# A change to a kernel

A Trainium2 kernel in Tile. Each change is traced through the code before it is run; then its result is given, and at the end why.

## The inputs

From the reference program:

~~~python
D_MODEL = 1024
BATCH = 1
SEQ = 1024
DEPTH = 2
N_A_LAYERS = DEPTH // 2
N_B_LAYERS = DEPTH - N_A_LAYERS
HEAD_DIM = 64
MIX_WIDTH = D_MODEL
MEM_HEADS = 4
MEM_WIDTH = MEM_HEADS * HEAD_DIM
N_MEM = 256
LRU_WIDTH = MIX_WIDTH - MEM_WIDTH
LRU_BLOCKS = 6
LRU_BLOCK = LRU_WIDTH // LRU_BLOCKS
CONV_WIDTH = 4
LRU_C = 8.0
SWA_Q_HEADS = (MIX_WIDTH - MEM_WIDTH) // HEAD_DIM
SWA_KV_HEADS = 4
SWA_GROUP = SWA_Q_HEADS // SWA_KV_HEADS
KV_WIDTH = SWA_KV_HEADS * HEAD_DIM
WINDOW = 128
BLOCK = 128
ROPE_DIM = HEAD_DIM // 4
ROPE_THETA = 500000.0
D_FF = -(-8 * D_MODEL // (3 * 256)) * 256
A_IN_WIDTH = 2 * LRU_WIDTH + MEM_WIDTH
B_IN_WIDTH = SWA_Q_HEADS * HEAD_DIM + MEM_WIDTH
EPS = 1e-6
NEG_INF = -1e30
kernel_name = "hybrid_rglru_swa_sink_yoco"
_drawn_inputs = setup_inputs
def setup_inputs(seed: int = 0) -> dict:
    key = jax.random.key(seed)
    ks = jax.random.split(key, 24)
    def nrm(k, shape, scale):
        return jax.random.normal(k, shape, dtype=jnp.float32) * scale
    def gain(k, shape):
        return 1.0 + 0.05 * jax.random.normal(k, shape, dtype=jnp.float32)
    u = jax.random.uniform(ks[14], (N_A_LAYERS, LRU_WIDTH), dtype=jnp.float32,
                           minval=0.81, maxval=0.998)
    a0 = jnp.sqrt(u)
    lru_lambda = jnp.log(a0) - jnp.log1p(-a0)
    return {
        "x": nrm(ks[0], (BATCH, SEQ, D_MODEL), 1.0),
        "mem": nrm(ks[1], (BATCH, N_MEM, D_MODEL), 1.0),
        "norm_mix_pre": gain(ks[2], (DEPTH, D_MODEL)),
        "norm_mix_post": gain(ks[3], (DEPTH, D_MODEL)),
        "norm_ffn_pre": gain(ks[4], (DEPTH, D_MODEL)),
        "norm_ffn_post": gain(ks[5], (DEPTH, D_MODEL)),
        "mem_norm": gain(ks[6], (D_MODEL,)),
        "w_mem_kv": nrm(ks[7], (DEPTH, D_MODEL, 2 * MEM_WIDTH), D_MODEL ** -0.5),
        "w_in_a": nrm(ks[8], (N_A_LAYERS, D_MODEL, A_IN_WIDTH), D_MODEL ** -0.5),
        "conv_w": nrm(ks[9], (N_A_LAYERS, CONV_WIDTH, LRU_WIDTH), CONV_WIDTH ** -0.5),
        "conv_b": nrm(ks[10], (N_A_LAYERS, LRU_WIDTH), 0.02),
        "w_gate_r": nrm(ks[11], (N_A_LAYERS, LRU_BLOCKS, LRU_BLOCK, LRU_BLOCK), LRU_BLOCK ** -0.5),
        "b_gate_r": nrm(ks[12], (N_A_LAYERS, LRU_WIDTH), 0.02),
        "w_gate_i": nrm(ks[13], (N_A_LAYERS, LRU_BLOCKS, LRU_BLOCK, LRU_BLOCK), LRU_BLOCK ** -0.5),
        "b_gate_i": nrm(ks[15], (N_A_LAYERS, LRU_WIDTH), 0.02),
        "lru_lambda": lru_lambda,
        "norm_kv": gain(ks[16], (D_MODEL,)),
        "w_kv_shared": nrm(ks[17], (D_MODEL, 2 * KV_WIDTH), D_MODEL ** -0.5),
        "w_in_b": nrm(ks[18], (N_B_LAYERS, D_MODEL, B_IN_WIDTH), D_MODEL ** -0.5),
        "sinks": nrm(ks[19], (N_B_LAYERS, SWA_Q_HEADS), 1.0),
        "w_out": nrm(ks[20], (DEPTH, MIX_WIDTH, D_MODEL), MIX_WIDTH ** -0.5),
        "w_ffn_in": nrm(ks[21], (DEPTH, D_MODEL, 2 * D_FF), D_MODEL ** -0.5),
        "w_ffn_out": nrm(ks[22], (DEPTH, D_FF, D_MODEL), D_FF ** -0.5),
    }
def setup_inputs(seed=0):
    import zlib
    import numpy as np
    out = dict(_drawn_inputs(seed))
    spreads = {}
    factors = {'mem_norm': 2.816, 'b_gate_r': 8.0, 'b_gate_i': 7.689, 'sinks': 18.023, 'norm_kv': 7.444}
    for name, (base, spread) in spreads.items():
        noise = np.random.default_rng([zlib.crc32(name.encode()), seed]).standard_normal(out[name].shape)
        drawn = base * np.exp(spread * noise) if base else spread * noise
        out[name] = __import__('jax').numpy.asarray(drawn.astype(out[name].dtype))
    for name, factor in factors.items():
        out[name] = (out[name] * factor).astype(out[name].dtype)
    return out
~~~

## The kernel

This version passes the check below. Parts that the changes do not touch are left out, as marked.

~~~python
from contextlib import ExitStack
import concourse.bass as bass
import concourse.tile as tile
from concourse import mybir
from concourse.masks import make_identity
F32 = mybir.dt.float32
F32R = mybir.dt.float32r
AF = mybir.ActivationFunctionType
ALU = mybir.AluOpType
AX = mybir.AxisListType
P = 128
D = 1024
T = 1024
H = 512
KT = D // P
NM = 256
FF = 2816
NFB = FF // P
NL = 6
EPS = 1e-6
NEG = -8e30
G_MEM, G_MIX_PRE, G_MIX_POST, G_FFN_PRE, G_FFN_POST, G_KV = 0, 8, 24, 40, 56, 72
C_CONV, C_CONVB, C_BR, C_BI, C_LAM, C_SINK = 80, 104, 110, 116, 122, 128
NC_COLS = 140
KSPLIT = 4
PLACED = 48
WARM, MEM_LATE, UNITS_A = 11, 2, ((0, 1, 0), (2, 0, 0))
A_PLACES, F_PLACES, END_PLACES = (72, 84), (10, 20, 100, 110), (30, 48)
PACED_FROM, PACED = 5, 22
W0_PLACE, IN_PLACES = 36, [120 + 10 * k for k in range(8)]
LATE_ORDER = [0, 1, 2, 3, 6, 7, 4, 5]
SPARE = [[("qs", "qs"), ("pb", "pb")], [("pb", "pb"), ("ph", "ph")]]
MIX_TAIL, OUT_LAG, MIX_PLACES = 2, 27, (10, 20, 108, 118)
QUOTA, MEM_UNITS = ([0] * 8 + [1] * 4, [1] * 6 + [2] * 6), (2, 5, 8, 12)
WEIGHT_LEAD, EVICT_LEAD, NORM_LEAD = 1000, 300, 300
NEXT_WEIGHTS = ([("wb", NL), ("wb", NL + 1), ("wk", 0), ("wk", 1), ("wv", 0), ("wv", 1)] +
                [("wb", j) for j in range(NL)] + [("wo", m) for m in range(KT)])
OPEN_LEAD = 150
POST_STEPS = range(4, 20, 2)
LATE_PRODUCTS, LAST_STEPS = (2, 5, 3), range(36, 132, 12)
OUT_PARTS = {1: (0, 0), 2: (1, 0), 3: (1, 0), 4: (1, 1), 5: (1, 1), 6: (0, 0), 7: (0, 1)}
NO_SYNC = mybir.DependencyInfo(mybir.DependencyClass.NoSync, mybir.DependencyReason.DATA)
SHUF = list(range(8, 16)) + list(range(0, 8)) + list(range(16, 32))
class Trunk:
    def __init__(self, ctx, tc, a):
        self.tc, self.nc, self.a = tc, tc.nc, a
        self.n = 0
        pool = lambda name, **kw: ctx.enter_context(tc.tile_pool(name=name, **kw))
        self.cp = pool("consts", bufs=1)
        self.ap = pool("act", bufs=16)
        self.fp = pool("acc", bufs=16)
        self.sp = pool("stat", bufs=1)
        self.dp = pool("dram", bufs=1, space=bass.MemoryType.DRAM)
        self.stack = None
        self.marks, self.mms, self.parted = [], [], {}
    def phase(self, name, psum, *pools):
        if self.stack is not None:
            self.stack.close()
        self.stack = ExitStack()
        self.pend, self.outs, self.chain, self.where = [], [], None, {}
        pool = lambda nme, **kw: self.stack.enter_context(
            self.tc.tile_pool(name=f"{nme}_{name}", bufs=1, reuse_waits="tile", **kw))
        for i, tags in enumerate(pools):
            p = pool(f"p{i}")
            self.where.update({tag: (p, n) for tag, n in tags.items()})
        self.ps = {k: (pool(k, space=bass.MemoryType.PSUM), n) for k, n in psum.items()}
    def tile(self, pool, bufs, tag, shape, dt):
        self.n += 1
        return pool.tile(list(shape), dt, tag=tag, bufs=bufs, name=f"{tag}_{self.n}")
    def psum(self, tag, shape=(P, H)):
        return self.tile(*self.ps[tag], tag, shape, F32)
    def t(self, tag, shape=(P, H), dt=F32):
        pool, n = self.where[tag] if tag in self.where else self.where["rest"]
        return self.tile(pool, n, tag, shape, dt)
    def acc_tile(self):
        return self.tile(self.fp, 16, "acc", (P, H), F32)
    def act_tile(self):
        return self.tile(self.ap, 16, "ah", (P, H), F32R), self.tile(self.ap, 16, "al", (P, H), F32R)
    def split(self, hi, lo, src, eng=None):
        self.cast = self.nc.scalar.copy(hi, src)
        return (eng or self.nc.vector).tensor_tensor(lo, src, hi.bitcast(F32), op=ALU.subtract)
    def table(self, *args, **kw):
        ins = self.nc.scalar.activation(*args, **kw)
        if self.chain is not None:
            self.tc.add_manual_dep(ins.ins, self.chain.ins.name, NO_SYNC, reason="activation table order")
        self.chain = ins
    def col(self, c):
        return self.cst[:, c:c + 1]
    def load(self, src, tag="ld", shape=(P, H)):
        w = src.shape[-1]
        x = self.t(tag, shape)
        self.nc.sync.dma_start(x[:, :w], src)
        return x[:, :w]
    def attend(self, unit=None):
        if unit is not None:
            self.pend.append(unit())
        while len(self.pend) > (unit is not None):
            self.outs.append(self.pend.pop(0)())
    def weight(self, src, gain=None, k=KT, tags=("wh", "wl"), eng=None):
        with self.tc.high_priority(offset=WEIGHT_LEAD):
            return self.load_weight(src, gain, k, tags, eng)
    def load_weight(self, src, gain=None, k=KT, tags=("wh", "wl"), eng=None):
        nc = self.nc
        m = D // k
        raw = self.t("wraw", (P, k, m))
        nc.sync.dma_start(raw, src)
        if gain is not None:
            nc.gpsimd.tensor_tensor(raw, raw, self.cst[:, gain:gain + k].unsqueeze(2).broadcast_to([P, k, m]),
                                    op=ALU.mult)
        wh, wl = (self.t(tag, (P, k, m), F32R) for tag in tags)
        self.split(wh, wl, raw, eng)
        return wh, wl
    def first_weight(self, src, w=None):
        raw = self.t("wraw", (P, KT, P))
        if w is None:
            whole = [self.t(tag, (P, KT, P), F32R) for tag in ("wh", "wl")]
            w = [[x[:, 4 * i:4 * i + 4] for x in whole] for i in range(2)]
        def piece(k0, k1):
            self.nc.sync.dma_start(raw[:, k0:k1], src[:, k0:k1])
            self.split(*(x[:, k0 % 4:k1 - k0 + k0 % 4] for x in w[k0 // 4]), raw[:, k0:k1])
        return w, piece
    def spare(self, i):
        return [[self.quad(self.t(tag, dt=F32R)) for tag in tags] for tags in SPARE[i]]
    def warm(self):
        out = self.psum("oo")
        for _ in range(WARM):
            self.nc.tensor.matmul(out[:, :P], self.ident, self.ident, start=True, stop=True)
    def proj(self, w, act, n, out=None, ks=None):
        nc = self.nc
        if out is None:
            out = self.psum("mm")
        ks = range(KT) if ks is None else ks
        ks = list(ks)
        for i, k in enumerate(ks):
            ah, al = act[n][k]
            wh, wl = (x[:, k % 4] for x in w[k // 4]) if isinstance(w, list) else (x[:, k] for x in w)
            self.mms += [nc.tensor.matmul(out, wh, al, start=i == 0, stop=False),
                         nc.tensor.matmul(out, wh, ah, start=False, stop=False),
                         nc.tensor.matmul(out, wl, ah, start=False, stop=i == len(ks) - 1)]
        return out
    def next_source(self, key):
        name, j = key
        if name == "wv":
            return self.a["wv"][:, 4 * j:4 * j + 4], G_KV + 4 * j, 4
        src = self.a[name][1, j] if name == "wo" else self.a[name][j]
        return src, {"wb": G_MIX_PRE + 8, "wk": G_KV}.get(name), KT
    def split_load(self, key, i):
        src, gain, k = self.next_source(key)
        raw = self.acc_tile().rearrange("p (k c) -> p k c", k=k // 2)
        self.after(self.nc.sync.dma_start(raw, src[:, i * k // 2:(i + 1) * k // 2]), self.evicted)
        return key, i, raw
    def split_store(self, key, i, raw):
# ... lines 153 to 158 left out
        if i == 0:
            self.parted[key] = self.dp.tile([2, P, D], F32, name=f"parted_{key[0]}{key[1]}")
        flat = raw.rearrange("p k c -> p (k c)")
        halves = [self.tile(self.fp, 16, "acc", (P, H), F32R) for _ in range(2)]
        self.after(nc.scalar.copy(halves[0], flat), self.evicted)
        nc.vector.tensor_tensor(halves[1], flat, halves[0].bitcast(F32), op=ALU.subtract)
        for x, d in zip(halves, (0, 1)):
            nc.sync.dma_start(self.parted[key][d, :, i * H:i * H + H], x.bitcast(F32))
    def keep(self, key, w):
        self.parted[key] = self.dp.tile([2, P, D], F32, name=f"kept_{key[0]}{key[1]}")
        for x, d in zip(w, self.parted[key]):
            self.nc.sync.dma_start(d.rearrange("p (k c) -> p k c", k=x.shape[1]), x.bitcast(F32))
    def fetch(self, key, k=KT):
        with self.tc.high_priority(offset=WEIGHT_LEAD):
            w = [self.t(tag, (P, k, D // k), F32R) for tag in ("wh", "wl")]
            for x, d in zip(w, self.parted[key]):
                self.nc.sync.dma_start(x.bitcast(F32), d.rearrange("p (k c) -> p k c", k=k))
        return tuple(w)
    def fetch_quads(self, key, prev):
        w = []
        for i in range(2):
            w.append([self.quad(x) for x in self.act_tile()])
            for x, d in zip(w[i], self.parted[key]):
                self.after(self.nc.sync.dma_start(x.bitcast(F32), self.quad(d[:, i * H:i * H + H])), prev)
        return w
    def sumsq(self, s, src, first, w=H, tag="sq", eng=None):
        nc = self.nc
        if first:
            nc.scalar.activation(s, src, AF.Square)
        else:
            q = self.t(tag)
            nc.scalar.activation(q[:, :w], src, AF.Square)
            (eng or nc.vector).tensor_tensor(s, s, q[:, :w], op=ALU.add)
    def sums(self, tiles, who, tags=(), w=H):
        seen = set()
        def take(m, x, q=None):
            i = int(who[m])
            eng, s = tiles[i]
            if i not in seen:
                seen.add(i)
                return self.nc.scalar.activation(s, x, AF.Square)
            if q is None:
                q = self.t(tags[m % len(tags)])[:, :w]
            self.square = self.nc.scalar.activation(q, x, AF.Square)
            self.summed = eng.tensor_tensor(s, s, q, op=ALU.add)
        return take
    def rcol(self, s, tag, w=H):
# ... lines 206 to 213 left out
        rc = self.tile(self.sp, 1, f"rc{tag}", (P, nb), F32)
        self.mean = nc.vector.tensor_scalar(rc, st[:, :nb], 1.0 / D, EPS, op0=ALU.mult, op1=ALU.add)
        self.pow = nc.gpsimd.tensor_tensor(rc, rc, self.mhalf[:, :nb], op=ALU.pow)
        return rc
    def spread(self, rc, rs=None):
        nc = self.nc
        nb = rc.shape[-1]
        br = self.psum("oo")
        self.marks.append([nc.tensor.matmul(br[:, j * P:(j + 1) * P], rc[:, j:j + 1].broadcast_to([P, P]), self.ident,
                                            start=True, stop=True) for j in range(nb)])
        if rs is None:
            return br
        nc.scalar.copy(rs, br[:, :nb * P])
        return rs
    def rstd(self, s, tag, own=None, w=H, copy=True):
        with self.tc.high_priority(offset=NORM_LEAD):
            rc = self.rcol(s, tag, w)
            if not copy:
                return rc, self.spread(rc)
            rs = self.t(own, (P, w)) if own else self.tile(self.sp, 1, f"rs{tag}", (P, w), F32)
            return rc, self.spread(rc, rs)
    def constants(self):
        nc, cp = self.nc, self.cp
        self.cst = cp.tile([P, NC_COLS], F32, name="cst")
        with self.tc.high_priority(offset=2 * WEIGHT_LEAD):
            nc.sync.dma_start(self.cst, self.a["cst"])
        self.ident = cp.tile([P, P], F32, name="ident")
        make_identity(nc, self.ident)
        self.ones = cp.tile([P, 1], F32, name="ones")
        nc.gpsimd.memset(self.ones, 1.0)
        self.mhalf = cp.tile([P, 4], F32, name="mhalf")
        nc.gpsimd.memset(self.mhalf, -0.5)
    def lambda_const(self, prev):
        nc, cp = self.nc, self.cp
        lam = self.cst[:, C_LAM:C_LAM + NL]
        t = [cp.tile([P, NL], F32, name=f"lam{i}") for i in range(5)]
        e, d, s, s2, h = t
        nc.scalar.activation(e, lam, AF.Abs)
        self.table(e, e, AF.Exp, scale=-1.0)
        self.after(nc.vector.tensor_scalar(d, e, 2.0, None, op0=ALU.add), prev)
        nc.vector.reciprocal(d, d)
        nc.vector.tensor_tensor(s, e, d, op=ALU.mult)
        nc.vector.tensor_tensor(s2, s, s, op=ALU.mult)
        self.after(nc.vector.memset(h, 1.0 / 19.0), prev)
        for q in (17, 15, 13, 11, 9, 7, 5, 3, 1):
            nc.vector.tensor_tensor(h, h, s2, op=ALU.mult)
            nc.vector.tensor_scalar(h, h, 1.0 / q, None, op0=ALU.add)
        nc.vector.tensor_tensor(h, h, s, op=ALU.mult)
        self.after(nc.vector.tensor_scalar(d, lam, 0.0, None, op0=ALU.min), prev)
        self.cl = cp.tile([P, NL], F32, name="cl")
        self.cl2 = cp.tile([P, NL], F32, name="cl2")
        nc.vector.scalar_tensor_tensor(self.cl, h, -2.0, d, op0=ALU.mult, op1=ALU.add)
        nc.vector.tensor_scalar(self.cl2, self.cl, 16.0, None, op0=ALU.mult)
        nc.vector.tensor_scalar(self.cl, self.cl, 8.0, None, op0=ALU.mult)
    def kdup(self, kf, r, kh, kl):
        nc = self.nc
        for o in (0, 64):
            nc.scalar.copy(kh[o:o + 64], kf[r:r + 64])
        for o in (0, 64):
            nc.vector.tensor_tensor(kl[o:o + 64], kf[r:r + 64], kh[r:r + 64].bitcast(F32), op=ALU.subtract)
    def qstack(self, qf, r, qs):
        nc = self.nc
        nc.scalar.copy(qs[r:r + 64], qf[r:r + 64])
        nc.vector.tensor_tensor(qs[64 - r:128 - r], qf[r:r + 64], qs[r:r + 64].bitcast(F32), op=ALU.subtract)
    def mem_kv(self, layer, mact, rcm, rsm):
        nc = self.nc
        kf, vf = (self.t(t).rearrange("p (i c) -> p i c", i=2) for t in ("gr", "gi"))
        for j in range(2):
            if layer == 0:
                with self.tc.high_priority(offset=WEIGHT_LEAD):
                    w, piece = self.first_weight(self.a["wmk"][layer, j], self.spare(1 - j))
                    for i in range(2):
                        piece(4 * i, 4 * i + 4)
            else:
                whole = self.weight(self.a["wmk"][layer, j])
                w = [[x[:, 4 * i:4 * i + 4] for x in whole] for i in range(2)]
            ps = self.psum("mm")
            for k in range(KT):
                wh, wl = (x[:, k % 4] for x in w[k // 4])
                nc.tensor.matmul(ps[:, :NM], wh, mact[k][1], start=k == 0, stop=False)
                nc.tensor.matmul(ps[:, :NM], wh, mact[k][0], start=False, stop=False)
                nc.tensor.matmul(ps[:, :NM], wl, mact[k][0], start=False, stop=k == KT - 1)
            nc.vector.tensor_tensor(kf[:, j], ps[:, :NM], rsm, op=ALU.mult)
        wv = [self.weight(self.a["wmv"][layer, :, 4 * j:4 * j + 4], k=4) for j in range(2)]
        for m in range(2):
            ps = self.psum("mm")
            for k in range(KT):
                wh, wl = wv[k // 4]
                ms = slice(m * P, m * P + P)
                nc.tensor.matmul(ps[:, :NM], mact[k][1][:, ms], wh[:, k % 4], start=k == 0, stop=False)
                nc.tensor.matmul(ps[:, :NM], mact[k][0][:, ms], wh[:, k % 4], start=False, stop=False)
                nc.tensor.matmul(ps[:, :NM], mact[k][0][:, ms], wl[:, k % 4], start=False, stop=k == KT - 1)
            nc.scalar.activation(vf[:, m], ps[:, :NM], AF.Copy, scale=rcm[:, m:m + 1])
        return kf, vf
    def mem_expand(self, kvf, j):
        kf, vf = kvf
        kh = self.t(f"mkh{j * self.mem_tags}", (P, 2, NM), F32R)
        kl = self.t(f"mkl{j * self.mem_tags}", (P, 2, NM), F32R)
        vv = self.t(f"mvv{j * self.mem_tags}", (P, 2, 2, P), F32R)
        for e in range(2):
            self.kdup(kf[:, j], 64 * e, kh[:, e], kl[:, e])
        for m in range(2):
            v3 = vf[:, m, j * P:j * P + P].rearrange("p (h d) -> p h d", d=64)
            self.split(vv[:, m, :, 0:64], vv[:, m, :, 64:128], v3)
        return kh, kl, vv
    def vsplit(self, vv, ps, rc):
        nc = self.nc
        p3 = ps.rearrange("p (h d) -> p h d", d=64)
        nc.scalar.activation(vv[:, :, 0:64], p3, AF.Copy, scale=rc)
        nc.vector.scalar_tensor_tensor(vv[:, :, 64:128], p3, rc, vv[:, :, 0:64].bitcast(F32),
                                       op0=ALU.mult, op1=ALU.subtract)
    def ptile(self, pt):
        ph, pl = self.t("ph", dt=F32R), self.t("pl", dt=F32R)
        self.split(ph, pl, pt)
        return ph, pl
    def head_out(self, o, y, r):
        nc = self.nc
        nc.scalar.copy(y[r:r + 64], o[64:128])
        nc.vector.tensor_tensor(y[r:r + 64], o[0:64], y[r:r + 64], op=ALU.add)
    def pairs(self):
        pb = []
        for _ in range(2):
            x = self.t("pb").rearrange("p (i c) -> p i c", i=2)
            pb += [x[:, 0], x[:, 1]]
        return pb
    def mem_unit(self, q, e, kv, y):
        nc = self.nc
        kh, kl, vv = kv
        qs = self.t("qs", dt=F32R)
        self.qstack(q, 64 * e, qs)
        pbs = self.pairs()
        nm = self.t("nm", (P, 4))
        sm = self.t("sm", (P, 4))
        for u in range(2):
            sc = self.psum("ss", (P, 2, NM))
            for i in range(2):
                b = 2 * u + i
                nc.tensor.matmul(sc[:, i], qs[:, b * P:b * P + P], kl[:, e], start=True, stop=False)
                nc.tensor.matmul(sc[:, i], qs[:, b * P:b * P + P], kh[:, e], start=False, stop=True)
            nc.vector.tensor_reduce(nm[:, 2 * u:2 * u + 2], sc, AX.X, ALU.max, negate=True)
            for i in range(2):
# ... lines 355 to 359 left out
        def out():
# ... lines 361 to 367 left out
            for m in range(2):
                ph, pl = pts[m]
                nc.tensor.matmul(o, vv[:, m, e], pl, start=m == 0, stop=False)
                last = nc.tensor.matmul(o, vv[:, m, e], ph, start=False, stop=m == 1)
            self.head_out(o, y, 64 * e)
            return last
        return out
    def mem_query(self, w, act, n, rs):
        y = self.acc_tile()
        self.nc.vector.scalar_tensor_tensor(y, self.proj(w, act, n), 0.125, rs, op0=ALU.mult, op1=ALU.mult)
        return y
    def mem_queries(self, ws, act, rs):
        mm, ps = self.nc.tensor.matmul, [self.psum("gt") for _ in ws]
# ... lines 381 to 390 left out
        return ys
    def lru_in(self, j, wx, wg, act, n, rs, prev=None):
        nc = self.nc
        xr = self.t("xr", (P, 3 + H))
        if n == 0:
            nc.gpsimd.memset(xr[:, 0:3], 0.0)
        else:
            nc.gpsimd.tensor_copy(xr[:, 0:3], self.halo[:, j])
        nc.vector.tensor_tensor(xr[:, 3:3 + H], self.proj(wx, act, n), rs, op=ALU.mult)
        if n == 0:
            nc.gpsimd.tensor_copy(self.halo[:, j], xr[:, H:3 + H])
        gg = self.acc_tile()
        nc.vector.tensor_tensor(gg, self.proj(wg, act, n), rs, op=ALU.mult)
        gwh = self.t("gwh", (P, 2, P), F32R)
        gwl = self.t("gwl", (P, 2, P), F32R)
        raw = self.t("graw", (P, 2, P))
        nc.sync.dma_start(raw, self.a["wg"][:, :, j])
        low = self.split(gwh, gwl, raw)
        if prev:
            self.after(self.cast, prev[0])
            self.after(low, prev[1])
        return j, xr, gg, gwh, gwl
    def lru_blocks(self, states, n, y, units=()):
        nc = self.nc
        work = []
        for j, xr, gg, gwh, gwl in states:
# ... lines 417 to 419 left out
            for i in range(3):
                nc.vector.scalar_tensor_tensor(xc, xr[:, i:i + H], cc(i), xc, op0=ALU.mult, op1=ALU.add)
            xh, xl = self.t("xh", dt=F32R), self.t("xl", dt=F32R)
            self.split(xh, xl, xc)
            gates = []
            for g, b in ((0, C_BR), (1, C_BI)):
# ... lines 426 to 428 left out
                nc.tensor.matmul(ps, gwl[:, g], xh, start=False, stop=True)
                gt = self.t("gr" if g == 0 else "gi")
                self.table(gt, ps, AF.Sigmoid, bias=self.col(b + j))
                gates.append(gt)
# ... lines 433 to 456 left out
    def mix_split(self, y, n, order, act=None):
        act = [None] * KT if act is None else act
        for k in order:
            act[k] = self.act_tile()
            self.split(*act[k], y[n][k])
        return act
    def mix_half(self, layer, act, order, steps, f, s):
        for i, (m, w) in steps:
            ps = self.proj(w(m), [act], 0, ks=order)
            f[m] = self.acc_tile()
            self.evict = self.nc.scalar.copy(f[m], ps)
            if i < KT - 1:
                self.sumsq(s[0], f[m], i == 0)
            else:
                s.append(self.t("sq"))
                self.nc.scalar.activation(s[1], f[m], AF.Square)
    def mix_out(self, layer, y, order, src, early, ld):
        nc = self.nc
        f, s, act = ([None] * KT, [None] * KT), [None, None], [None, None]
        hx = self.dp.tile([D, T], F32, name=f"hx{layer}")
        room = self.where["wh"][1] if layer else 2 + len(SPARE)
        held = {}
# ... lines 479 to 492 left out
        def again(m):
            if layer or m >= len(SPARE):
                return self.fetch(("wo", m))
            w = self.spare(m)
            for i in range(2):
                for x, d in zip(w[i], self.parted["wo", m]):
                    nc.sync.dma_start(x.bitcast(F32), self.quad(d[:, i * H:i * H + H]))
            return w
        def finish(n, rs, ld, s, rsn):
            total = self.t(s, (P, H))
            self.post(f[n], rs, n, G_MIX_POST + 8 * layer, lambda k: self.load(self.part(src, k, n), *ld[k % len(ld)]),
                      hx, self.sums([(self.nc.vector, total)], "00000000"))
            act[n] = self.scaled(f[n], self.rstd(total, f"n{n}", rsn)[1], G_FFN_PRE + 8 * layer)
# ... lines 506 to 542 left out
        return f, act, hx, lambda *tags: finish(1, rs1, *tags)
    def part(self, src, k, n, cs=slice(0, H)):
        return src[k * P:k * P + P, n * H + cs.start:n * H + cs.stop]
    def post(self, f, rs, n, gpost, resid, spill, take=None, cs=slice(0, H), steps=()):
        nc = self.nc
        for k in range(KT):
            x = f[k][:, cs]
            ins = nc.vector.tensor_tensor(x, x, rs, op=ALU.mult)
            if steps:
                self.after(ins, steps[k])
            r = resid(k)
            nc.vector.scalar_tensor_tensor(x, x, self.col(gpost + k), r, op0=ALU.mult, op1=ALU.add)
            nc.sync.dma_start(self.part(spill, k, n, cs), x)
            if take:
                take(k, x, r)
    def scaled(self, f, rs, gain):
        act, low = [], []
        for k in range(KT):
            ins = self.nc.vector.scalar_tensor_tensor(f[k], f[k], self.col(gain + k), rs, op0=ALU.mult, op1=ALU.mult)
            if k > 1:
                self.after(ins, low[k - 2])
            act.append(self.act_tile())
            low.append(self.split(*act[k], f[k]))
        return act
    def quad(self, x):
        return x.rearrange("p (k c) -> p k c", k=4)
    def quads(self, tag, *srcs):
        tiles = []
        for src in srcs:
            for i in range(2):
                tiles.append(self.t(tag, (P, 4, P)))
                self.nc.sync.dma_start(tiles[-1], src[:, 4 * i:4 * i + 4])
        return tiles
    def ffn_first(self, layer, tiles):
        ws = []
        for b in range(2):
            ws.append([])
            for u in range(2):
                with self.tc.high_priority(offset=WEIGHT_LEAD):
                    for i, raw in enumerate(self.quads("wq", self.a["wi"][layer, u * NFB + b])):
                        w = [self.quad(x) for x in tiles[b][2 * u + i]]
                        self.split(*w, raw)
                        ws[b].append(w)
        return ws
    def ffn_plain(self, ws, act):
        nc, mm = self.nc, self.nc.tensor.matmul
        ps = [[self.psum("mm") for _ in range(2)] for _ in range(2)]
        mms, hid = [], []
        def step(b, ks):
            for k in ks:
                xh, xl = act[k]
                for u in range(2):
                    wh, wl = (v[:, k % 4] for v in ws[b][2 * u + k // 4])
                    mms.extend([mm(ps[b][u], wh, xl, start=k == 0, stop=False),
                                mm(ps[b][u], wh, xh, start=False, stop=False),
                                mm(ps[b][u], wl, xh, start=False, stop=k == KT - 1)])
# ... lines 599 to 609 left out
    def product(self, out, w, x, start=True):
        mm, ins = self.nc.tensor.matmul, []
        for k in range(4):
            wh, wl = (v[:, k] for v in w)
            xh, xl = x[k]
            ins += [mm(out, wh, xl, start=start and k == 0, stop=False, skip_group_check=not start),
                    mm(out, wh, xh, start=False, stop=False, skip_group_check=not start),
                    mm(out, wl, xh, start=False, stop=k == 3, skip_group_check=not start)]
        return ins
# ... lines 619 to 625 left out
        def mul(i, x, y):
            hid[i] = self.t("hd")
            return nc.vector.tensor_tensor(hid[i], x, y, op=ALU.mult)
        def source(i):
            if i in (5, 6) and 5 not in made:
                made[5] = self.t("x", (P, 4, P))
                eng.tensor_tensor(made[5], a21, a22, op=ALU.add)
                eng.tensor_tensor(a21, a11, a21, op=ALU.subtract)
            if i == 6:
                eng.tensor_tensor(a11, made[5], a11, op=ALU.subtract)
            if i == 3:
                eng.tensor_tensor(a12, a12, a11, op=ALU.subtract)
            return {1: a11, 2: a12, 3: a12, 4: a22, 5: made.get(5), 6: a11, 7: a21}[i]
        def copy(i, ps):
            part[i] = self.t({1: "c1", 5: "c7", 6: "c6"}[i])
            return nc.scalar.copy(part[i], ps)
        def gate(i, ps):
            add(part[i], part[i], ps)
            return nc.scalar.activation(part[i], part[i], AF.Silu)
# ... lines 645 to 666 left out
    def finished(self, block):
        for _ in block:
            pass
        return self.hid
    def out_weights(self, layer, p):
        nc = self.nc
        a11, a21, a12, a22 = parts = self.quads("wp", *(self.a["wf"][layer, 2 * p + i] for i in range(2)))
        first = nc.vector.tensor_tensor(a22, a21, a22, op=ALU.add)
        self.after(first, self.evicted)
        nc.vector.tensor_tensor(a21, a11, a21, op=ALU.subtract)
        nc.vector.tensor_tensor(a11, a22, a11, op=ALU.subtract)
        nc.vector.tensor_tensor(a12, a12, a11, op=ALU.subtract)
        for i, x in enumerate(parts):
            nc.sync.dma_start(self.wz[p, i // 2][:, 4 * (i % 2):4 * (i % 2) + 4], x)
# ... lines 681 to 696 left out
    def out_operands(self, layer, i, p, xs, ws):
        nc = self.nc
        block, half = OUT_PARTS[i]
        src = self.wz[p, block] if i in (3, 5, 6, 7) else self.a["wf"][layer, 2 * p + block]
        with self.tc.high_priority(offset=WEIGHT_LEAD):
            for (hi, lo), tag, d in ((xs, f"th2{p % 4}", self.xz[i][p]),
                                     (ws, "wp" if p % 5 in (1, 3) else "wq", src[:, 4 * half:4 * half + 4])):
                raw = self.t(tag, d.shape)
                nc.sync.dma_start(raw, d)
                self.split(hi, lo, raw)
        return xs, ws
    def out_step(self, ps, xs, ws, p, cs=slice(0, H), start=True, ms=range(4)):
        mm, (xh, xl), (wh, wl) = self.nc.tensor.matmul, xs, ws
        ins = []
        for m in ms:
            ins += [mm(ps[m], wh[:, m], xl[:, cs], start=start and p == 0, stop=False, skip_group_check=not start),
                    mm(ps[m], wh[:, m], xh[:, cs], start=False, stop=False, skip_group_check=not start),
                    mm(ps[m], wl[:, m], xh[:, cs], start=False, stop=p == NFB // 2 - 1, skip_group_check=not start)]
        return ins
    def out_product(self, layer, i, ps=None):
# ... lines 717 to 730 left out
    def after(self, ins, prev):
        self.tc.add_manual_dep(ins.ins, prev.ins.name, NO_SYNC, reason="order of products")
    def pin(self, mms, i, g):
        self.after(g[0], mms[i - 1])
        self.place(mms, [g], [i])
    def place(self, mms, marks, places):
        for i, g in zip(places, marks):
            for x in mms[i:i + PLACED]:
                self.after(x, g[-1])
    def ffn(self, layer, x, act, hx, finish, dst, final):
# ... lines 741 to 773 left out
        self.xz = {i: self.dp.tile([half, P, H], F32, name=f"xz{layer}_{i}", tag=f"xz{layer}_{i}")
                   for i in range(1, 8)}
        self.wz = self.dp.tile([half, 2, P, KT, P], F32, name=f"wz{layer}", tag=f"wz{layer}")
        todo = [] if final else [(key, i) for key in NEXT_WEIGHTS for i in range(2)]
        ready = []
        def ahead(n):
            for x in ready:
                self.split_store(*x)
            ready[:] = [self.split_load(*todo.pop(0)) for _ in range(min(n, len(todo)))]
# ... lines 783 to 799 left out
        def total(i, outs, ps=None):
            ps, order[i] = self.out_product(layer, i, ps)
            for o, x in outs:
                for m in range(4):
                    with self.tc.high_priority(offset=EVICT_LEAD):
                        if x is None:
                            nc.scalar.copy(o[m], ps[m])
                        else:
                            nc.vector.tensor_tensor(o[m], x[m], ps[m], op=ALU.add)
            return ps
        def resid(n, tags):
            x = [self.load(self.part(hx, k, n), tags[k % len(tags)]) for k in range(KT)]
            return lambda k, cs=slice(0, H): x[k][:, cs]
        def squares(f, tags, who, own):
            tiles = [(e, self.t(tag)) for e, tag in tags]
            take = self.sums(tiles, who, own)
            for m in range(KT):
                take(m, f[m - 4])
            return [x for _, x in tiles]
        ps, w0 = None, []
# ... lines 820 to 831 left out
        ps = total(5, [(c12, c12), (c22, c22)] if final else [(part, None)])
# ... lines 833 to 840 left out
            def fin():
                s = self.t("s")
                for k in range(KT):
                    self.sumsq(s, f1[k], k == 0)
                rs1 = self.rstd(s, "p")[1]
                return self.ffn_post(f1, rs1, 1, gpost, lambda k: self.load(self.part(hx, k, 1), "pb"), dst)
# ... lines 847 to 878 left out
    def ffn_post(self, f, rs, n, gpost, resid, dst, steps=()):
        nc = self.nc
        acts = []
        for k in range(KT):
            ins = nc.vector.scalar_tensor_tensor(f[k], f[k], self.col(gpost + k), rs, op0=ALU.mult, op1=ALU.mult)
            if steps:
                self.after(ins, steps[k])
            nc.vector.tensor_tensor(f[k], f[k], resid(k), op=ALU.add)
            nc.sync.dma_start(self.part(dst, k, n), f[k])
            acts.append(self.act_tile())
            self.split(*acts[k], f[k])
        return acts, f
    def run(self):
        a = self.a
        self.constants()
        self.h1 = self.dp.tile([D, T], F32, name="h1")
        self.kv1 = [self.dp.tile([P, H], F32, name=f"mkv1_{i}") for i in range(2)]
# ... lines 896 to 913 left out
    def layer_a(self):
# ... lines 915 to 918 left out
        def inputs(n, before=()):
# ... lines 920 to 961 left out
        mean, prev = self.mean, (self.square, self.summed)
        marks = self.marks[:2]
        self.mms = []
        for n in range(2):
# ... lines 966 to 974 left out
            for j0 in range(0, NL, 2):
                cur = []
                for j in (j0, j0 + 1):
# ... lines 978 to 989 left out
                    if n == 0 and j == MEM_LATE:
                        for d, t_ in zip(self.kv1, self.mem_kv(1, *mem)):
                            nc.sync.dma_start(d, t_.rearrange("p i c -> p (i c)"))
                for _ in range(UNITS_A[n][j0 // 2]):
                    self.attend(units.pop(0))
# ... lines 995 to 999 left out
            if n == 0:
                for i, x in zip(IN_PLACES, nxt[2]):
                    self.after(x, self.mms[i])
        return y, [6, 7, 0, 1, 2, 3, 4, 5]
    def rope(self, q, ps, tab):
        nc = self.nc
        r = self.t("r")
        nc.vector.tensor_tensor(q, ps, tab[0], op=ALU.mult)
        nc.vector.stream_shuffle(r, ps, SHUF)
        nc.gpsimd.tensor_tensor(r, r, tab[1], op=ALU.mult)
        nc.gpsimd.tensor_tensor(q, q, r, op=ALU.add)
    def swa_unit(self, h, n, q, kk, vv, mask):
        nc = self.nc
        g = h // 3
        sink = self.col(C_SINK + h)
        qs = self.t("qs", dt=F32R)
        self.qstack(q, 64 * (h % 2), qs)
        pb = self.pairs()
        nm = self.t("nm", (P, 4))
        es = self.t("es", (P, 4))
        sm = self.t("sm", (P, 4))
        lo = [P if 4 * n + i == 0 else 0 for i in range(4)]
        for i in range(4):
            if i % 2 == 0:
                pair = self.psum("ss", (P, 2, NM))
            sc = pair[:, i % 2]
            qb = qs[:, i * P:i * P + P]
            if i == 0:
                parts = [(P, kk[g][n], slice(0, P))]
                if n == 1:
                    parts.insert(0, (0, kk[g][0], slice(H - P, H)))
            else:
                parts = [(0, kk[g][n], slice((i - 1) * P, (i + 1) * P))]
            for c, (kh, kl), ks in parts:
                o = sc[:, c:c + ks.stop - ks.start]
                nc.tensor.matmul(o, qb, kl[:, ks], start=True, stop=False)
                nc.tensor.matmul(o, qb, kh[:, ks], start=False, stop=True)
            for b in (i - 1, i) if i % 2 else ():
                nc.vector.tensor_tensor_reduce(pb[b][:, lo[b]:], pair[:, b % 2, lo[b]:], mask[:, lo[b]:], 0.125, sink,
                                               op0=ALU.add, op1=ALU.max, accum_out=nm[:, b:b + 1])
        nc.vector.tensor_scalar(nm, nm, -1.0, None, op0=ALU.mult)
        self.table(es, nm, AF.Exp, bias=sink)
        for i in range(4):
            self.table(pb[i][:, lo[i]:], pb[i][:, lo[i]:], AF.Exp, bias=nm[:, i:i + 1],
                                 accum_out=sm[:, i:i + 1])
        nc.vector.tensor_tensor(sm, sm, es, op=ALU.add)
        nc.vector.reciprocal(sm, sm)
        for i in range(4):
            nc.gpsimd.tensor_scalar(pb[i][:, lo[i]:], pb[i][:, lo[i]:], sm[:, i:i + 1], 1.0,
                                    op0=ALU.mult, op1=ALU.mult)
        def out():
            pts = []
            for c in range(2):
                tp = self.psum("tt")
                pt = self.t("ph", dt=F32R), self.t("pl", dt=F32R)
                i0 = 1 if c == 1 and n == 0 else 0
                for i in range(i0, 4):
                    side = (i + c + 1) % 2
                    nc.tensor.transpose(tp[:, i * P:i * P + P], pb[i][:, side * P:side * P + P], self.ident)
                self.split(pt[0][:, i0 * P:], pt[1][:, i0 * P:], tp[:, i0 * P:])
                pts.append(pt)
            o = self.psum("oo")
            runs = [(0, 0, 2, 0), (2, 2, 4, 0), (1, 1, 3, 1), (3, 3, 4, 1)] + [(-1, 0, 1, 1)] * n
            mms = [(vv[4 * n + b][:, g], x, slice(i0 * P, i1 * P)) for b, i0, i1, c in runs for x in pts[c][::-1]]
            for c, (v, x, sl) in enumerate(mms):
                last = nc.tensor.matmul(o[:, sl], v, x[:, sl], start=c == 0, stop=c == len(mms) - 1)
            self.head_out(o, q, 64 * (h % 2))
            return last
        return out
    def layer_b(self, h0, finish):
        nc, a = self.nc, self.a
        mask = self.t("mask", (P, 2 * P))
        nc.sync.dma_start(mask, a["mask"])
        y = [[None] * KT for _ in range(2)]
        kk = [[None] * 2 for _ in range(4)]
        vv = [None] * 8
        self.mem_tags = 1
        def half(n, act, f, w0, done):
            acts = [act, act]
            s = self.t("s")
            take = self.sums([(nc.vector, s)], "00000000", ("sq",))
            for k in range(KT):
                take(k, f[k])
            rc = self.rcol(s, f"n{n}")
            rs = self.spread(rc, self.t("rsn"))
            tab = []
            for name in ("cos", "sin"):
                t_ = self.t(name)
                nc.sync.dma_start(t_, a[name][:, n * H:n * H + H])
                nc.gpsimd.tensor_tensor(t_, t_, rs, op=ALU.mult)
                tab.append(t_)
            for j in range(2):
                w = w0.pop(0) if w0 else self.fetch(("wb", NL + j))
                y[n][NL + j] = self.mem_query(w, acts, n, rs)
                done()
            for j in range(2):
                kf = self.t("kf")
                w = w0.pop(0) if w0 else self.fetch(("wk", j))
                self.rope(kf, self.proj(w, acts, n), tab)
                for e in range(2):
                    gi = 2 * j + e
                    if n == 0:
                        kk[gi][n] = self.t(f"kh{gi}", dt=F32R), self.t(f"kl{gi}", dt=F32R)
                    else:
                        kk[gi][n] = self.act_tile()
                    self.kdup(kf, 64 * e, *kk[gi][n])
                done()
            wv = [self.fetch(("wv", j), 4) for j in range(2)]
            for i in range(4):
                ps = self.psum("mm")
                sl = slice(i * P, i * P + P)
                for k in range(KT):
                    wh, wl = wv[k // 4]
                    ah, al = act[k]
                    nc.tensor.matmul(ps[:, :NM], al[:, sl], wh[:, k % 4], start=k == 0, stop=False)
                    nc.tensor.matmul(ps[:, :NM], ah[:, sl], wh[:, k % 4], start=False, stop=False)
                    nc.tensor.matmul(ps[:, :NM], ah[:, sl], wl[:, k % 4], start=False, stop=k == KT - 1)
                if n == 0:
                    v = self.t(f"vv{i}", dt=F32R)
                else:
                    if i % 2 == 0:
                        vt = self.act_tile()
                    v = vt[i % 2]
                vv[4 * n + i] = v.rearrange("p (g c) -> p g c", g=4)
                self.vsplit(vv[4 * n + i], ps[:, :NM], rc[:, i:i + 1])
                if i % 2:
                    done()
            for j in range(NL):
                y[n][j] = self.acc_tile()
                self.rope(y[n][j], self.proj(self.fetch(("wb", j)), acts, n), tab)
                done()
        kvf = [self.load(d, "pb").rearrange("p (i c) -> p i c", i=2) for d in self.kv1]
        kv = {}
        def units(n):
            us = []
            def mem(j, e):
                if not kv:
                    kv.update({i: self.mem_expand(kvf, i) for i in range(2)})
                return self.mem_unit(y[n][NL + j], e, kv[j], y[n][NL + j])
            for j in range(2):
                for e in range(2):
                    us.append(lambda j=j, e=e: mem(j, e))
            for h in range(2 * NL):
                us.append(lambda h=h: self.swa_unit(h, n, y[n][h // 2], kk, vv, mask))
            return us
        ready = []
        def step(n):
            us, at = units(n), [0]
            def done():
                i = at[0]
                at[0] += 1
                if n == 1 and i == PACED_FROM:
                    self.mms = []
                if n == 0 and i == 9:
                    h1.extend(finish())
                if i == 3:
                    for j, u in enumerate(us[:4]):
                        ready.insert(MEM_UNITS[j], u)
                elif i >= 6:
                    ready.extend(us[2 * i - 8:2 * i - 6])
                for _ in range(min(QUOTA[n][i], len(ready))):
                    self.attend(ready.pop(0))
# ... lines 1162 to 1167 left out
_INS = ["xT", "memT", "cst", "wmk", "wmv", "wa", "wg", "wo", "wi", "wf", "wk", "wv", "wb", "mask", "cos", "sin"]
def _arrange(i):
# ... lines 1170 to 1184 left out
    o["cst"] = np.concatenate(c, axis=1)
    o["wmk"] = np.stack([mt(i["w_mem_kv"][l][:, :NM]) for l in range(2)])
    o["wmv"] = np.stack([kt(i["w_mem_kv"][l][:, NM:]) for l in range(2)])
    o["wa"] = mt(i["w_in_a"][0])
    o["wg"] = np.stack([i[nme][0].transpose(1, 0, 2) for nme in ("w_gate_r", "w_gate_i")], axis=1)
    o["wo"] = np.stack([mt(i["w_out"][l]) for l in range(2)])
    o["wi"] = np.stack([mt(i["w_ffn_in"][l]) for l in range(2)])
    o["wf"] = i["w_ffn_out"].reshape(2, NFB, P, 8, P)
    o["wk"] = mt(i["w_kv_shared"][:, :NM])
    o["wv"] = kt(i["w_kv_shared"][:, NM:])
    o["wb"] = mt(i["w_in_b"][0])
    q, c_ = np.arange(P)[:, None] + P, np.arange(2 * P)[None, :]
# ... lines 1197 to 1200 left out
    cos, sin = np.cos(ang).T, np.sin(ang).T
# ... lines 1202 to 1206 left out
def build(nc, aps):
    with tile.TileContext(nc, schedule_with_timeline_sim=True) as tc, ExitStack() as ctx:
        Trunk(ctx, tc, aps).run()
def kernel(**inputs):
# ... lines 1211 to 1216 left out
    for name in _INS:
        arr = arranged[name]
        arrays[f"in_{name}_dram"] = arr
        aps[name] = nc.dram_tensor(f"in_{name}_dram", arr.shape, F32, kind="ExternalInput").ap()
    aps["out"] = nc.dram_tensor("out_0_dram", (D, T), F32, kind="ExternalOutput").ap()
# ... lines 1222 to 1225 left out
~~~

## The check

Each version is built for the chip and then run in the instruction-level simulator with its race detector on. The run must end, and the outputs must be finite and agree with the reference within bounds. A version can fail by a data race, a semaphore race, a deadlock, NaN or inf, wrong values, a read of memory that it has not written, or a refusal by the build. The simulator fills memory that was never written with NaN and refuses most reads of bytes that still belong to an earlier tile. Tile gives a tile its slot at its first write; tiles of one tag take their slots in the order in which the code first writes them, while other ready work may be reordered; a deadlock over slots is found when the kernel is built.

## Change 1, to the kernel above

~~~diff
--- before.py
+++ after.py
@@ -36,6 +36,7 @@
 NEXT_WEIGHTS = ([("wb", NL), ("wb", NL + 1), ("wk", 0), ("wk", 1), ("wv", 0), ("wv", 1)] +
                 [("wb", j) for j in range(NL)] + [("wo", m) for m in range(KT)])
 OPEN_LEAD = 150
+KEYS = "kf", "pb"
 POST_STEPS = range(4, 20, 2)
 LATE_PRODUCTS, LAST_STEPS = (2, 5, 3), range(36, 132, 12)
 OUT_PARTS = {1: (0, 0), 2: (1, 0), 3: (1, 0), 4: (1, 1), 5: (1, 1), 6: (0, 0), 7: (0, 1)}
@@ -265,6 +266,13 @@
         nc.vector.scalar_tensor_tensor(self.cl, h, -2.0, d, op0=ALU.mult, op1=ALU.add)
         nc.vector.tensor_scalar(self.cl2, self.cl, 16.0, None, op0=ALU.mult)
         nc.vector.tensor_scalar(self.cl, self.cl, 8.0, None, op0=ALU.mult)
+    def kdup_far(self, kf, r, kh, kl, prev):
+        here = slice(r, r + 64)
+        low = self.split(kh[here], kl[here], kf[here])
+        self.after(self.cast, prev[0])
+        self.after(low, prev[1])
+        for x in (kh, kl):
+            self.nc.sync.dma_start(x[64 - r:128 - r].bitcast(F32), x[here].bitcast(F32))
     def kdup(self, kf, r, kh, kl):
         nc = self.nc
         for o in (0, 64):
@@ -319,9 +327,9 @@
     def vsplit(self, vv, ps, rc):
         nc = self.nc
         p3 = ps.rearrange("p (h d) -> p h d", d=64)
-        nc.scalar.activation(vv[:, :, 0:64], p3, AF.Copy, scale=rc)
-        nc.vector.scalar_tensor_tensor(vv[:, :, 64:128], p3, rc, vv[:, :, 0:64].bitcast(F32),
-                                       op0=ALU.mult, op1=ALU.subtract)
+        return (nc.scalar.activation(vv[:, :, 0:64], p3, AF.Copy, scale=rc),
+                nc.vector.scalar_tensor_tensor(vv[:, :, 64:128], p3, rc, vv[:, :, 0:64].bitcast(F32),
+                                               op0=ALU.mult, op1=ALU.subtract))
     def ptile(self, pt):
         ph, pl = self.t("ph", dt=F32R), self.t("pl", dt=F32R)
         self.split(ph, pl, pt)
@@ -1092,17 +1100,10 @@
                 w = w0.pop(0) if w0 else self.fetch(("wb", NL + j))
                 y[n][NL + j] = self.mem_query(w, acts, n, rs)
                 done()
+            kfs = [self.t(tag) for tag in KEYS]
             for j in range(2):
-                kf = self.t("kf")
                 w = w0.pop(0) if w0 else self.fetch(("wk", j))
-                self.rope(kf, self.proj(w, acts, n), tab)
-                for e in range(2):
-                    gi = 2 * j + e
-                    if n == 0:
-                        kk[gi][n] = self.t(f"kh{gi}", dt=F32R), self.t(f"kl{gi}", dt=F32R)
-                    else:
-                        kk[gi][n] = self.act_tile()
-                    self.kdup(kf, 64 * e, *kk[gi][n])
+                self.rope(kfs[j], self.proj(w, acts, n), tab)
                 done()
             wv = [self.fetch(("wv", j), 4) for j in range(2)]
             for i in range(4):
@@ -1121,7 +1122,14 @@
                         vt = self.act_tile()
                     v = vt[i % 2]
                 vv[4 * n + i] = v.rearrange("p (g c) -> p g c", g=4)
-                self.vsplit(vv[4 * n + i], ps[:, :NM], rc[:, i:i + 1])
+                prev = self.vsplit(vv[4 * n + i], ps[:, :NM], rc[:, i:i + 1])
+                if i == 3:
+                    for gi in range(4):
+                        if n == 0:
+                            kk[gi][n] = self.t(f"kh{gi}", dt=F32R), self.t(f"kl{gi}", dt=F32R)
+                        else:
+                            kk[gi][n] = self.act_tile()
+                        self.kdup_far(kfs[gi // 2], 64 * (gi % 2), *kk[gi][n], prev)
                 if i % 2:
                     done()
             for j in range(NL):
~~~

### Trace

1. Hunks in order.
   - `KEYS = "kf", "pb"` names two tags.
   - `kdup_far` is new. It splits one 64-row half of `kf` into `kh`/`kl`, adds two NoSync edges, and issues two SBUF-to-SBUF DMAs on sync that fill the other 64 rows.
   - `vsplit` now returns its ScalarE and VectorE instructions.
   - In `half`, `kfs = [self.t(tag) for tag in KEYS]` replaces the per-j `kf`. The `kk` allocation and the duplication leave the wk loop.
   - In the wv loop, `prev` is taken, and at `i == 3` four `kk` pairs are allocated and filled, before `done()`.

2. Tags and shapes. `self.t` defaults to `(P, H)` F32. The old `self.t("kf")` and `pairs()`' `self.t("pb")` use that same shape, so `kfs[0]` and `kfs[1]` are 128 x 512 fp32. Neither adds a tag or a slot, since `phase` is not edited. `kf` now serves one tile per half instead of two, so its own count suffices. There is no space growth.

3. Halves in `kdup_far`.
   - For gi=0, r=0: `here` is rows 0:64 and the DMA target is `x[64:128]`. For gi=1, r=64: `here` is 64:128 and the target is 0:64. gi=2 and gi=3 repeat this on `kfs[1]`.
   - The old `kdup` put `kf[r:r+64]` into both 64-row halves of `kh` and the residue into both halves of `kl`. The new code leaves the same bytes: high part and `kf - kh` in `here`, copied unchanged to the other half.
   - `qstack` places the high query in rows r and the low in 64-r. Both meet the same key rows, so the products stand.
   - Index `gi // 2`, `64 * (gi % 2)` matches the old `gi = 2 * j + e`, `64 * e`.

4. Operand legality.
   - ScalarE copies 64 rows at start 0 or 64, SBUF to SBUF.
   - VectorE's two inputs `kf[here]` and `kh[here].bitcast(F32)` start in the same quadrant, so the quadrant hazard of the Trainium skill's VectorE page does not arise.
   - Both DMA sides are bitcast to F32, so there is no cast. The same page family ties casts to GpSimd issue, and here sync only copies. Each side has 64 partitions in dim 0 and 512 contiguous elements; source and target rows are disjoint.
   - The F32R bytes being copied were already produced by a copy or subtract into an F32R tile. `fetch` likewise carries such bytes by an F32 bitcast.

5. Is the DMA ordered with its neighbours? It reads `kh[here]`, written on ScalarE, and `kl[here]`, written on VectorE. It writes rows that matmuls read later. All go through tile views inside the context, with no critical section, so the RAW and WAR edges are derived and the semaphores generated. `after` only adds NoSync edges and takes none away. A matmul over `kl[:, ks]` overlaps both the VectorE rows and the DMA rows and waits for both.

6. Can the new edges make a cycle? `self.cast` comes from the `split` just called, so it is the `kh` copy. It is placed behind `prev[0]`, a ScalarE activation; `low` goes behind `prev[1]`, on VectorE. The engines match within each pair. `prev` depends on the `ps` matmuls of wv i=3, on `rc`, and on `vv`. None reads `kk` or `kfs`, so there is no edge back.

7. Are `kk` entries set before their first reader? The `done()` indices are 0,1 for mem queries; 2,3 for wk; 4 after wv i=1; 5 after wv i=3; 6..11 for wb.
   - Half 0: `QUOTA[0]` is 0 through index 7, so the first unit runs at 8. `kk[*][0]` was filled before `done` 5.
   - Half 1: at indices 2, 3 and 4 one leftover unit each may run. SWA units of half 1 enter `ready` only at `i >= 6`; those taken earlier were built by `units(0)` with n=0 and read `kk[g][0]`. At 3 the inserted half-1 units are memory ones, which use `kv`, not `kk`.
   - Every half-1 SWA unit therefore follows the fill.

8. The `ah`/`al` rings, 16 each. In half 1 the old write order was four `kk` pairs, then two `vt` pairs. Now it is two `vt` pairs, then four `kk` pairs. Half 1's activations take 8, plus 6, making 14 of 16. Half 0's 8 are released by its own last projection, which depends on none of these. `vt[0]` is written at even i and `vt[1]` at odd i, each before any `kk` tile. The omitted ffn lines may use `fetch_quads`, but the number of tiles wanted in this phase has not changed.

9. Does the longer-lived `pb` tile lock the tag? In half 0 the `kvf` loads come first in the code and hold two `pb` until `mem_expand`. `kfs[1]` is then a third, and it is released after gi=3, before any unit at 8 or `finish()` at 9. Neither its write nor its release needs a `pb` written later. A depth of at least 3 is needed, and the `phase` line of this layer is left out. However, a unit takes two, and the unit before it has its `out()` called only after the next has been built; that pattern suggests 4 or more.

10. Half 1 with an assumed depth of 4. After `done` 2 the pending unit U1 holds two and U0's two are freed by its `out`. `kfs[1]` takes one of these. At `done` 3, U2 needs two: one is free and one comes from U1. U1's `out` comes later in the code, but it needs `tt`, `ph`, `pl` and `oo`, not U2's `pb` or `ss`, so ready work can run ahead. `kfs[1]` itself is released by `kdup_far`, which waits on wv i=3 matmuls and `vsplit`; these use `mm` and act slots, no `pb`. The `self.mms = []` reset for pacing is at index 5, after this window. No closed ring is seen. A correction to step 9: the `tile()` call for `kfs[1]` comes before `done` 2's unit, but its slot is given at its write in `rope`, after that unit's writes, so the early call holds nothing.

11. Are the sources intact when split late? `kfs[0]` and `kfs[1]` are separate tiles. `rope` writes each fully (`q` multiply, then GpSimd add) and nothing writes them again. The late split reads final values, and a later `pb` tile in the slot of `kfs[1]` must wait for the gi=3 reads. The next half's `kf` waits for gi=1's reads.

12. Sync queue. Four calls issue eight DMAs, each waiting on a compute producer. Weight fetches behind them on sync are delayed, but those producers need only wv weights, fetched earlier in code and at raised priority. The delay is time only. The source rows are held until completion, because slot release depends on all accessors.

13. Weighing. Values, indices and ordering close. The riskiest new access is the cross-half DMA into `x[64 - r:128 - r]`, closed by the tracked `split(kh[here], kl[here], kf[here])` before it and the matmul reads after it. The remaining doubt is `pb` depth, whose line is omitted; step 10 found no ring at 4. The forecast is that the version passes.

Verdict before the run: it passes the check (chance of passing: 84 in 100).

### Result

The version passed the check. It also gave the right result on a Trainium2 chip.

## Why change 1 passed

A near version deadlocked:

~~~text
DeadlockException: Deadlock detected!
Tile cos_2226_10317 (needed by I-10318, InstDMACopy from kernel.py::1096) is waiting for a slot of tag 'cos' of pool 'p2_b' (bufs=1); all of that tag's slots are held by cos_2059_9472.
Tile sin_2227_10320 (needed by I-10321, InstDMACopy from kernel.py::1096) is waiting for a slot of tag 'sin' of pool 'p2_b' (bufs=1); all of that tag's slots are held by sin_2060_9475.
Tile r_2072_9593 (needed by I-9595, InstStreamShuffle from kernel.py::1016) is waiting for a slot of tag 'r' of pool 'p3_b' (bufs=1); all of that tag's slots are held by r_2066_9533.
[cut]
~~~

From that version to this one:

~~~diff
--- before.py
+++ after.py
@@ -37,5 +37,5 @@
                 [("wb", j) for j in range(NL)] + [("wo", m) for m in range(KT)])
 OPEN_LEAD = 150
-KEYS = "kf", "r"
+KEYS = "kf", "pb"
 POST_STEPS = range(4, 20, 2)
 LATE_PRODUCTS, LAST_STEPS = (2, 5, 3), range(36, 132, 12)
~~~

The easiest place to break is the life of `kfs[1]`. `self.rope(kfs[j], self.proj(w, acts, n), tab)` writes it, but its last readers are the `kdup_far` calls under `if i == 3:`, in the last pass of the wv loop. Its tag must therefore still have a free slot for whatever tile of that tag the code in between needs in order to finish. `KEYS = "kf", "pb"` avoids the clash inside `rope`, which takes only `r = self.t("r")`; in half 1 the units run in between do take `pb`.

The near version had `KEYS = "kf", "r"`. In `rope`, the first multiply writes `q`, which is `kfs[1]`, and takes the only `r` slot. `nc.vector.stream_shuffle(r, ps, SHUF)` then needs a second one, while `q` is still to be read by the final add and later by `kdup_far`. The message names this: `r_2072_9593`, needed by I-9595, an InstStreamShuffle, with the bufs=1 slot held by `r_2066_9533`. That holder is likely `kfs[1]` of half 0. The waits for `cos` and `sin` are likely half 1's tables queued behind the stalled half 0.

The ring follows from the code and the printed slot rule; bufs=1 for `r` comes from the message. With `pb`, units also compete for slots, and its depth is not printed. The passing build shows that this depth suffices.

The trace in hindsight. The forecast was right. Steps 9 and 10 decided it: they followed the longer life of `kfs[1]` against its tag's other users. Their depth was a guess ("suggests 4 or more", "assumed depth of 4") because the `phase` line is left out. The pass settles that no slot ring forms, but not the number.

The trace did not compare the tag with the scratch tile `r` inside `rope`, where the near version broke.

Step 12 is false in "those producers need only wv weights": `kdup_far` splits `kf`, which `rope` makes from the wk projection and `tab`; the wv weights enter through the edges to `prev`. Those wk fetches also stand earlier in the code.

Step 9's "A depth of at least 3 is needed" does not follow: `mem_expand`, which releases the two `kvf` tiles, does not read `kfs[1]` and may be scheduled ahead of it.

Step 8's 14 of 16 recounts correctly as 8 + 2 + 4.

To carry over. When a change keeps a tile alive past its old last reader and gives it another pool tag, list every tile of that tag first written before the new last reader, scratch tiles inside called helpers included, and check that none must get its slot before the long-lived tile can be released, unless the tag has a slot to spare for it.
